# A change to a kernel

A Trainium2 kernel in raw Bass. Each change is traced through the code before it is run; then its result is given, and at the end why.

## The inputs

From the reference program:

~~~python
D_MODEL = 1024
BATCH = 1
SEQ = 256
DEPTH = 1
D_MIX = D_MODEL
ATTN_HEAD_DIM = 64
ATTN_HEADS = (D_MIX // 2) // ATTN_HEAD_DIM
ATTN_KV_HEADS = 2
ATTN_WIDTH = ATTN_HEADS * ATTN_HEAD_DIM
ATTN_KV_WIDTH = ATTN_KV_HEADS * ATTN_HEAD_DIM
WINDOW = 128
BLOCK = 128
ROPE_THETA = 10000.0
GLA_HEADS = 4
GLA_WIDTH = D_MIX - ATTN_WIDTH
GLA_DV = GLA_WIDTH // GLA_HEADS
GLA_DK = GLA_DV // 2
GLA_QK_WIDTH = GLA_HEADS * GLA_DK
GLA_GATE_RANK = 16
GLA_GATE_TAU = 16.0
GLA_CHUNK = 64
D_FF = 2816
PLE_DIM = 256
EPS = 1e-6
IN_SIZES = (ATTN_WIDTH, ATTN_KV_WIDTH, ATTN_KV_WIDTH,
            GLA_QK_WIDTH, GLA_QK_WIDTH, GLA_WIDTH, GLA_GATE_RANK, GLA_WIDTH)
D_IN = sum(IN_SIZES)
DEPTH_2 = 2
N_AB_LAYERS = (DEPTH_2 + 1) // 2
N_C_LAYERS = DEPTH_2 // 2
M_HEADS = 4
M_QK_DIM = 64
M_V_DIM = 128
M_CHUNK = 64
GATE_SOFTCAP = 15.0
G_HEADS = 4
G_K_DIM = 128
G_V_DIM = 128
G_CHUNK = 64
SHORT_CONV = 4
C_HEADS = 8
C_K_DIM = D_MODEL // C_HEADS
C_V_DIM = D_MODEL // C_HEADS
C_CHUNK = 32
def setup_inputs(seed=0):
    out = dict(first_inputs(seed))
    for name, value in second_inputs(seed + 1).items():
        if name != "x":
            out[name + "_2"] = value
    return out
def setup_inputs(seed=0):
    import zlib
    import numpy as np
    out = dict(_drawn_inputs(seed))
    spreads = {}
    factors = {'q_norm': 6.104,
     'k_norm': 5.215,
     'attn_sinks': 31.34,
     'ple_gate_norm': 3.801,
     'ffn_conv_b_2': 2.739}
    for name, (base, spread) in spreads.items():
        noise = np.random.default_rng([zlib.crc32(name.encode()), seed]).standard_normal(out[name].shape)
        drawn = base * np.exp(spread * noise) if base else spread * noise
        out[name] = __import__('jax').numpy.asarray(drawn.astype(out[name].dtype))
    for name, factor in factors.items():
        out[name] = (out[name] * factor).astype(out[name].dtype)
    return out
~~~

## The kernel

This version passes the check below. Parts that the changes do not touch are left out, as marked.

~~~python
from contextlib import ExitStack
import numpy as np
import concourse.bass as bass
from concourse import mybir
F32 = mybir.dt.float32
F32R = mybir.dt.float32r
U32 = mybir.dt.uint32
ALU = mybir.AluOpType
ACT = mybir.ActivationFunctionType
AX_X = mybir.AxisListType.X
P = 128
SEQ = 256
NT = SEQ // P
D = 1024
KC = D // P
F = 2816
FC = F // P
GROUP = 256
GROUPS = F // GROUP
BANK = 512
# ... lines 21 to 23 left out
EPS = 1e-6
# ... lines 25 to 30 left out
def shape_constants():
    j = np.arange(P)[:, None]
    i = np.arange(P)[None, :]
    parts = {"ident": (j == i), "upper": (j <= i)}
# ... lines 35 to 57 left out
    def did(self, engine, name):
        assert name not in self.made, name
        self.count[engine] = self.count.get(engine, 0) + 1
        self.made[name] = (f"{engine}_done", self.count[engine])
        return self.sem(f"{engine}_done"), 1
    def after(self, name):
        if self.numbered is None:
            return self.sem("pe_done"), 1
        s, n = self.numbered[name]
        return self.sem(s), n
def build(nc, A, out, numbered, stop=None):
    const_at, _ = shape_constants()
    ctx = ExitStack()
    with ctx:
        steps = Steps(nc, ctx, numbered)
        after = steps.after
# ... lines 74 to 80 left out
        xh = sb("xh", [P, KC, SEQ], F32R)
        xl = sb("xl", [P, KC, SEQ], F32R)
        hidh = sb("hidh", [P, 2, 2, SEQ], F32R)
        hidl = sb("hidl", [P, 2, 2, SEQ], F32R)
# ... lines 85 to 91 left out
        class Columns:
            def __init__(self, tile):
                self.tile, self.n = tile, 0
            def take(self, n, parts=P):
                a = self.tile[0:parts, self.n:self.n + n]
                self.n += n
                assert self.n <= self.tile.shape[1], self.n
                return a
        few = Columns(small)
        def bank(b, a=0, n=BANK):
            return psum[:, b, a:a + n]
# ... lines 103 to 108 left out
        nrm = arena[:, 11776:13824].rearrange("p (t d) -> p t d", t=NT)
        emb = arena[:, 0:2048].rearrange("p (t d) -> p t d", t=NT)
        sgm = arena[:, 2048:4096].rearrange("p (t d) -> p t d", t=NT)
# ... lines 112 to 114 left out
        lo_done = sem("lo_done")
        used = sem("used")
# ... lines 117 to 119 left out
        hid_lo = sem("hid_lo")
# ... lines 121 to 123 left out
        params = sem("params")
        x_in = [sem(f"x_in{t}") for t in range(NT)]
        ident_in = sem("ident_in")
# ... lines 127 to 140 stand in the diff
            gain_at[name] = (n, counts[n % 2])
        def pool_gain(pool, name):
            n, _ = gain_at[name]
            if n >= 2:
                pool.wait_ge(*after(GAINS[n - 2][2]))
            at = 0
            for v in GAINS[n][1]:
# ... lines 148 to 160 left out
        FFN = SWIGLU + CONVFF
        first_slot, total_slots = {}, 0
        for part, slots in PARTS:
            first_slot[part] = total_slots
            total_slots += slots
        def sp_slot(sp, s, i, shape, parts):
            if not (isinstance(i, int) and s + RING * i < RING):
                sp.wait_ge(lo_done, 2 * (s - RING) + 2 + 2 * RING * i)
# ... lines 169 to 173 left out
        def sp_gate_up(sp, s, i, n, g):
            wg, wu, _ = FFN[n]
# ... lines 176 to 204 left out
        def split_hi(act, p, shape=(4, 512), i=0):
# ... lines 206 to 209 left out
            r, hi, _ = piece_of(p, shape)
            nc.scalar.activation(hi, r, ACT.Copy).then_inc(hi_done, 1)
        def split_lo(dve, p, shape=(4, 512), i=0):
            dve.wait_ge(hi_done, p + 1 + 2 * RING * i)
            r, hi, lo = piece_of(p, shape)
            nc.vector.tensor_tensor(lo, r, hi.bitcast(F32), ALU.subtract).then_inc(lo_done, 1)
        def weights(p, a, b):
            return (whi[:, p % RING, 0:a * b].rearrange("p (a b) -> p a b", a=a),
                    wlo[:, p % RING, 0:a * b].rearrange("p (a b) -> p a b", a=a))
        def three(pe_out, sh, sl, mh, ml, start, stop):
            nc.tensor.matmul(pe_out, sh, mh, start=start, stop=False, skip_group_check=True)
            nc.tensor.matmul(pe_out, sh, ml, start=False, stop=False, skip_group_check=True)
            return nc.tensor.matmul(pe_out, sl, mh, start=False, stop=stop, skip_group_check=True)
        def pe_turn(pe, X, t, b, to, tile, ready):
            pe.wait_ge(*after(ready))
            for c in range(4):
                last = nc.tensor.transpose(bank(to, c * P, P), tile[:, t, b * BANK + c * P:b * BANK + c * P + P], ident)
            last.then_inc(*steps.did("pe", f"{X}.T{t}{b}"))
# ... lines 228 to 230 left out
        def act_turn(act, X, t, b, at):
            src, hi, _ = turned(t, b, at)
            act.wait_ge(*after(f"{X}.T{t}{b}"))
            nc.scalar.activation(hi, src, ACT.Copy).then_inc(*steps.did("act", f"{X}.xh{t}{b}"))
        def dve_turn(dve, X, t, b, at):
            src, hi, lo = turned(t, b, at)
            dve.wait_ge(*after(f"{X}.xh{t}{b}"))
            nc.vector.tensor_tensor(lo, src, hi.bitcast(F32), ALU.subtract).then_inc(*steps.did("dve", f"{X}.xl{t}{b}"))
        half_power = few.take(64)
        def pool_rstd(pool, name, total, n, count, scratch):
            nc.gpsimd.tensor_scalar(scratch, total, 1.0 / count, EPS, ALU.mult, ALU.add)\
                .then_inc(*steps.did("pool", f"{name}.mean"))
            pool.wait_ge(*after(f"{name}.mean"))
            nc.gpsimd.tensor_tensor(scratch, scratch, half_power[:, 0:n], ALU.pow)\
                .then_inc(*steps.did("pool", name))
        ADD = {"ffn0": 0.5, "mix0o": 1.0, "ffn1": 0.5}
        POST = {"abo": "abp", "ffn2": "ffn2p", "hgo": "hgp", "ffn3": "ffn3p"}
# ... lines 248 to 256 stand in the diff
        def product_ready(prev, t, b):
            if (t, b) == (1, 1):
# ... lines 259 to 326 stand in the diff
                nc.vector.tensor_tensor(cut(nrm, t, b), bank(2 * t + b), g[:, b * BANK:b * BANK + BANK], ALU.mult)\
                    .then_inc(*steps.did("dve", f"{prev}.p{t}{b}"))
# ... lines 329 to 404 stand in the diff
        def pe_piece(pe, p, hi, lo, start, i=0, tile=None):
            pe.wait_ge(lo_done, p + 1 + 2 * RING * i)
            wh, wl = weights(p, 1, D)
            for t, b in BANKS:
                if tile in (None, t):
                    tok, col = slice(t * P, t * P + P), slice(b * BANK, b * BANK + BANK)
# ... lines 411 to 428 stand in the diff
                wait_turned(pe, part, 0)
# ... lines 430 to 436 stand in the diff
        def pe_unit(pe, p, rows=(), columns=(), shape=(4, 512), which=(0, 1, 2, 3), tile=None):
            for k in which:
                pe.wait_ge(lo_done, p + k + 1)
                wh, wl = weights(p + k, shape[0] // 2, shape[1])
                for kk in range(2):
                    kc = 2 * k + kk
                    for c0, c1, outs, starts in rows:
                        for t in range(NT) if tile is None else (tile,):
                            tok = slice(t * P, t * P + P)
                            last = three(outs[t], xh[:, kc, tok], xl[:, kc, tok], wh[:, kk, c0:c1], wl[:, kk, c0:c1],
# ... lines 447 to 450 left out
                if tile != 0:
                    last.then_inc(used, 1)
# ... lines 453 to 455 left out
        def splits(split, eng, p, shape=(4, 512), which=(0, 1, 2, 3)):
            for k in which:
                split(eng, p + k, shape)
        def pe_gate_up(pe, n, g, q, p, i):
            if not isinstance(g, int) or n * GROUPS + g >= 2:
                pe.wait_ge(hid_lo, g + n * GROUPS - 1)
            for k in range(4):
                if isinstance(g, int) and g == 0 and k % 2 == 0:
                    wait_turned(pe, f"ffn{n}", k // 2)
                pe.wait_ge(lo_done, p + k + 1 + 2 * RING * i)
                wh, wl = weights(p + k, 2, 512)
                for kk in range(2):
                    kc = 2 * k + kk
                    for c in range(2):
                        for j in range(2):
                            col = slice(256 * j + 128 * c, 256 * j + 128 * c + 128)
# ... lines 472 to 474 left out
                last.then_inc(used, 1)
        def pe_down(pe, n, g, q, p, i):
            pe.wait_ge(hid_lo, g + n * GROUPS + 1)
            for c in range(2):
                pe_piece(pe, p + c, hidh[:, q, c, :], hidl[:, q, c, :], False, i)
        def pe_ffn(pe, n):
# ... lines 481 to 484 left out
            for b in range(4):
                nc.tensor.matmul(bank(b), zero_r[:, :], xh[:, 0:2, :], start=True, stop=True, skip_group_check=True)
            def body(i):
                for half in range(2):
                    q = p + 4 + 6 * half
                    pe_gate_up(pe, n, i * 2 + half + 1, (half + 1) % 2, q, i)
                    pe_down(pe, n, i * 2 + half, half, q + 4, i)
            ffn_loop(pe, body)
# ... lines 493 to 504 stand in the diff
            G0 = n * GROUPS
            first = isinstance(g, int) and g == 0
            act.wait_ge(used, p + 2 * RING * i - (0 if first else 2))
# ... lines 508 to 516 left out
            act.wait_ge(conv_all, g + (G0 - 2 * GROUPS) + 1)
# ... lines 518 to 520 left out
        def dve_hidden(dve, n, g, q, i):
# ... lines 522 to 527 left out
            dve.wait_ge(conv_mid, g + (G0 - 2 * GROUPS) + 1)
            for k, done in ((1, conv_one), (0, conv_all)):
                if k == 0:
                    dve.wait_ge(conv_one, g + (G0 - 2 * GROUPS) + 1)
# ... lines 532 to 549 left out
        def act_ffn(act, n, following):
            p = 2 * first_slot[f"ffn{n}"]
            def body(i):
                for half in range(2):
                    q, g = p + 4 + 6 * half, i * 2 + half
                    early = 4 if isinstance(g, int) and g == 0 else 2
# ... lines 556 to 575 left out
            tail_splits(13)
            act_hid_hi(act, n, g, 0, b + 16, 0)
# ... lines 578 to 584 stand in the diff
                for half in range(2):
                    q, g = p + 4 + 6 * half, i * 2 + half
                    early = 4 if isinstance(g, int) and g == 0 else 2
                    for k in range(early):
                        split_lo(dve, q + k, i=i)
                    dve_hidden(dve, n, g, half, i)
                    for k in range(early, 4):
# ... lines 592 to 607 left out
            tail_splits(13)
            dve_hid_lo(dve, n, g, 0)
# ... lines 610 to 616 stand in the diff
            if st in ("ple", "ab"):
                first_pieces(split, eng, st, (4, 5))
        def first_pieces(split, eng, st, which):
            for k in which if st in stages else ():
                if st in ("ple", "ab"):
                    first, shape = (2 * first_slot["emb"], (2, D)) if st == "ple" else (2 * first_slot["ab"], (8, 16))
                    split(eng, first + k, shape if k < 2 else (4, 512) if st == "ab" else (2, D))
                else:
                    split(eng, 2 * first_slot[st] + k)
# ... lines 626 to 692 left out
        def dve_a_sums(dve):
            sq = sqa.rearrange("p (t n) -> p t n", t=NT)
            ss = a_ss.rearrange("p (t k) -> p t k", t=NT)
# ... lines 696 to 698 left out
        def dve_a_rows(dve):
# ... lines 700 to 716 left out
            for name, n, out_, heads in (("k", kn, kr, 2), ("q", qn, qr, 8)):
# ... lines 718 to 721 left out
                lo, hi = slice(0, 32), slice(32, 64)
# ... lines 723 to 927 left out
        def dve_level_l(dve, X, n, half, q, k, e, l, ready=()):
# ... lines 929 to 1106 left out
        def dve_mix0(dve):
# ... lines 1108 to 1139 left out
            for t in range(NT):
                dve_turn(dve, "mix0o", t, 1, 6 + t)
            out_splits(split_lo, dve, "mix0o", (7,))
            first_pieces(split_lo, dve, "ffn1", (0, 1))
        def pe_turn_p(pe):
            for c in range(2):
                for t in range(NT):
                    last = nc.tensor.transpose(bank(6, c * 256 + t * P, P), p_rows[:, t, c * P:c * P + P], ident)
# ... lines 1148 to 1158 stand in the diff
            p = 2 * first_slot["emb"]
            for c in range(2):
                pe.wait_ge(lo_done, p + c + 1)
# ... lines 1162 to 1168 stand in the diff
            pe_out_last(pe, "ple")
        def made(t):
            return psum[:, 4 + 2 * t:6 + 2 * t, :]
        def act_ple(act):
            total = emb_sums[0]
            act.wait_ge(used, 2 * first_slot["ple"])
            for t in range(NT):
                nc.scalar.activation(rows(sgm[:, t, :]), made(t), ACT.Square, accum_out=total[:, t:t + 1])\
# ... lines 1177 to 1183 stand in the diff
            for t in range(NT):
                pool.wait_ge(*after(f"emb.ss{t}"))
                pool_rstd(pool, f"emb.r{t}", total[:, t:t + 1], 1, D, r[:, t:t + 1])
        def dve_ple(dve):
            _, r = emb_sums
            g = gain_of(dve, "emb")
            for t in range(NT):
                dve.wait_ge(*after(f"emb.r{t}"))
# ... lines 1192 to 1198 stand in the diff
        Y = {"dk": arena[:, 0:1024], "dq": arena[:, 1024:2048], "dv": arena[:, 2048:3072], "mqk": arena[:, 8192:9216]}
        krow, qrow, vb = arena[:, 3072:4096], arena[:, 4096:5120], arena[:, 5120:6144]
        kb, kbT, kT2, qT2 = arena[:, 6144:7168], arena[:, 7168:8192], arena[:, 0:1024], arena[:, 1024:2048]
# ... lines 1202 to 1223 left out
        def pe_conv_unit(pe, name, ready=()):
# ... lines 1225 to 1228 left out
        def act_conv_first(act, name):
            act.wait_ge(used, ab_p[name] + 4)
            b = conv_banks(name)
            for c in range(4):
                last = nc.scalar.activation(Y[name][:, c * 256:c * 256 + 256], bank(b[c // 2], (c % 2) * 256, 256), ACT.Identity,
                                            scale=conv_tap(name, 3, c))
            last.then_inc(*steps.did("act", f"{name}.c3"))
        def dve_conv_rest(dve, name):
            b = conv_banks(name)
            for k in (2, 1, 0):
                dve.wait_ge(*after(f"{name}.c{k + 1}"))
                lag = 3 - k
                for c in range(4):
                    y = Y[name][:, c * 256 + lag:c * 256 + 256]
                    last = nc.vector.scalar_tensor_tensor(y, bank(b[c // 2], (c % 2) * 256, 256 - lag), conv_tap(name, k, c), y,
                                                          ALU.mult, ALU.add)
                last.then_inc(*steps.did("dve", f"{name}.c{k}"))
        def act_conv_silu(act, name):
            act.wait_ge(*after(f"{name}.c0"))
# ... lines 1248 to 1254 stand in the diff
                        for kk in range(4):
                            kc = 4 * m + kk
                            tok = slice(t * P, t * P + P)
                            last = three(bank(7, t * 16, 16), xh[:, kc, tok], xl[:, kc, tok], wh[:, kk, :], wl[:, kk, :],
                                         start=(kc == 0 and t == 0), stop=(kc == KC - 1))
                        if t == 1:
                            last.then_inc(used, 1)
                pe_unit(pe, ab_p["mv"], rows=[(0, 512, [bank(0), bank(1)], (True, True))], which=(k,), tile=t)
            pe_between(pe, "ab", piece)
            pe_conv_unit(pe, "mqk")
        def dve_gates(dve):
            dve.wait_ge(used, ab_p["small"] + 2)
            z, src = by_t(gz), bank(7, 0, 32).rearrange("p (t n) -> p t n", t=NT)
            b = spread["ab_m_gate_bias_2"].unsqueeze(1).broadcast_to([P, NT, 8])
            nc.vector.tensor_tensor(z[:, :, 0:8], src[:, :, 0:8], b, ALU.add).then_inc(*steps.did("dve", "gate.if"))
            dt = spread["ab_g_dt_bias_2"].unsqueeze(1).broadcast_to([P, NT, 4])
            nc.vector.tensor_tensor(z[:, :, 8:12], src[:, :, 8:12], dt, ALU.add).then_inc(*steps.did("dve", "gate.a"))
            nc.vector.tensor_copy(z[:, :, 12:16], src[:, :, 12:16]).then_inc(*steps.did("dve", "gate.b"))
        def act_gates(act):
            act.wait_ge(*after("gate.b"))
            nc.scalar.activation(by_t(gth), by_t(gz)[:, :, 0:8], ACT.Tanh, scale=1.0 / 15.0).then_inc(*steps.did("act", "gate.th"))
# ... lines 1276 to 1279 left out
            nc.scalar.activation(e[:, :, 4:8], e[:, :, 4:8], ACT.Exp, scale=-1.0).then_inc(*steps.did("act", "gate.ea"))
            nc.scalar.activation(e[:, :, 0:4], by_t(gcap)[:, :, 4:8], ACT.Exp, scale=-1.0).then_inc(*steps.did("act", "gate.ef"))
# ... lines 1282 to 1768 left out
        h_at, h_cross = (arena[:, 9216:10240], hq[0]), arena[:, 10240:10752]
        h_sil = (arena[:, 10752:11776], hk[0])
# ... lines 1771 to 1777 stand in the diff
        H_BANK = {0: 0, 1: 4, 2: 2, 3: 6, 4: 2, 5: 6, 6: 6, 7: 2}
        LEVEL_BANK = (0, 4)
        O_BANK = (2, 6)
        LEVEL_ORDER = [8, 0, 1, 2, 3, 4, 5, 6, 7]
        LEAD = 2
        AFTER = [1, 1, 1, 2, 1, 2, 1, 1, 2, 1, 1, 1, 2, 1, 2, 2, 0, 0]
        H_STEPS = [(u, n) for u in range(2) for n in LEVEL_ORDER]
        def pieces_after(g):
            first = LEAD + sum(AFTER[:g])
# ... lines 1787 to 1789 left out
        def dve_bounds(dve):
            nc.vector.tensor_tensor(lb_d, lb_logits[:, 8:16], lb_logits[:, 0:8], ALU.subtract).then_inc(*steps.did("dve", "lb.d"))
        def act_bounds(act):
            act.wait_ge(*after("lb.d"))
            nc.scalar.activation(lb, lb_d, ACT.Sigmoid).then_inc(*steps.did("act", "lb.s"))
            nc.scalar.activation(rest, lb_d, ACT.Sigmoid, scale=-1.0).then_inc(*steps.did("act", "lb.rest"))
# ... lines 1796 to 1798 left out
        def act_h_forget(act, u):
            act.wait_ge(used, hu(HF[u]) + 4)
            f = wide2(H_BANK[HF[u]])
            nc.scalar.activation(hb[u], f, ACT.Sigmoid).then_inc(*steps.did("act", f"hf{u}.s"))
            nc.scalar.activation(hk[u], f, ACT.Sigmoid, scale=-1.0).then_inc(*steps.did("act", f"hf{u}.k"))
# ... lines 1804 to 1806 left out
            for x in range(4):
                t = slice(x * SEQ, x * SEQ + SEQ)
                col = slice(4 * u + x, 4 * u + x + 1)
# ... lines 1810 to 1892 left out
        def dve_h_exponents(dve, m):
            u, n = divmod(m, 8)
            ready = [f"hb{u}{x}" for x in range(4)] + ([f"h{(m - 2) // 8}.l{(m - 2) % 8}"] if m >= 2 else [])
            dve_level_x(dve, f"h{u}", n, ALL_LEVELS[n], hb[u], h_e[u][n % 2], ready)
        def dve_h_decayed(dve, m):
            u, n = divmod(m, 8)
            if m >= 2:
                v, k = divmod(m - 2, 8)
                ready = [f"h{v}.P{k}"]
            else:
                ready = []
# ... lines 1904 to 1917 left out
        def act_h_square(act, u):
            act.wait_ge(*after(f"h{u}.O"))
            b = O_BANK[u]
            nc.scalar.activation(by_t(h_sq[u]), psum[:, b:b + 2, :], ACT.Square).then_inc(*steps.did("act", f"ho{u}.sq"))
        def act_h_rstd(act, u):
            act.wait_ge(*after(f"ho{u}.ss"))
            nc.scalar.activation(h_r[u], h_ss[u], ACT.Ln, scale=1.0 / P, bias=eps_col).then_inc(*steps.did("act", f"ho{u}.lr"))
            act.wait_ge(*after(f"ho{u}.lr"))
            nc.scalar.activation(h_r[u], h_r[u], ACT.Exp, scale=-0.5).then_inc(*steps.did("act", f"ho{u}.r"))
        def dve_h_sums(dve, u):
            dve.wait_ge(*after(f"ho{u}.sq"))
            nc.vector.tensor_reduce(h_ss[u], h_sq[u].rearrange("p (k d) -> p k d", d=P), AX_X, ALU.add).then_inc(*steps.did("dve", f"ho{u}.ss"))
        def dve_h_out_gain(dve, u):
# ... lines 1931 to 1933 left out
            nc.vector.tensor_tensor(mix[:, :, 512 * u:512 * u + 512], psum[:, b:b + 2, :],
                                    g[:, 512 * u:512 * u + 512].unsqueeze(1).broadcast_to([P, NT, 512]), ALU.mult)\
                .then_inc(*steps.did("dve", "hg.last" if u else "ho0.g"))
        def dve_h_out_gate(dve, u, t):
            dve.wait_ge(*after("hg.last" if u else "ho0.g"))
# ... lines 1939 to 1942 left out
                last = nc.vector.scalar_tensor_tensor(m, m, h_r[u][:, 4 * t + x:4 * t + x + 1], tok_head(h_sil[u])(t, x),
                                                      ALU.mult, ALU.mult)
# ... lines 1945 to 1952 stand in the diff
                    pe.wait_ge(*after("hs1"))
                    for t in range(NT):
                        pe_turn(pe, "hgo", t, 0, 6 + t, mix, f"hgo.m0{t}")
# ... lines 1956 to 2084 left out
        def pool_params(pool):
# ... lines 2086 to 2102 left out
            for dst, src in loads:
                pool.dma_start(dst, src).then_inc(params, 16)
# ... lines 2105 to 2121 left out
                at += n
            last.then_inc(*steps.did("dve", "params"))
        STAGES = ["ffn0", "mix0", "ffn1", "ple", "ab", "ffn2", "hg", "ffn3"]
# ... lines 2125 to 2131 stand in the diff
        def _(sp):
            sp.dma_start(h[:, 0, :], A["x"][0, 0:P, :]).then_inc(x_in[0], 16)
            for st in stages:
                if st.startswith("ffn"):
                    sp_ffn(sp, int(st[3]))
                elif st == "mix0":
                    sp_mix0(sp)
                else:
                    for part in {"ple": ("emb", "ple"), "ab": ("ab", "abo"), "hg": ("hg", "hgo")}[st]:
# ... lines 2141 to 2143 left out
            for t, b in BANKS:
                sp.wait_ge(*after(f"{last}.h{t}{b}"))
                sp.dma_start(cut(o, t, b), cut(h, t, b)).then_inc(out_sem, 16)
            sp.wait_ge(out_sem, 64)
        @block.gpsimd
        def _(pool):
            nc.gpsimd.memset(half_power, -0.5).then_inc(*steps.did("pool", "half_power"))
            gains = iter([g[0] for g in GAINS])
            next_gain(pool, gains)
            pool.wait_ge(*after("half_power"))
            for prev, st in steps_of:
# ... lines 2155 to 2166 left out
                if st == "ple":
# ... lines 2168 to 2170 left out
                if st == "ab":
                    pool_ab(pool, gains)
                if st == "hg":
                    pool_hg(pool, gains)
# ... lines 2175 to 2180 stand in the diff
                if st and st.startswith("ffn"):
                    act_ffn(act, int(st[3]), following[st])
                if st == "mix0":
                    act_mix0(act)
                if st == "ple":
                    act_ple(act)
                if st == "ab":
                    act_ab(act)
                if st == "hg":
                    act_hg(act)
        @block.vector
        def _(dve):
            nc.vector.memset(zero_r[:, :].bitcast(F32), 0.0).then_inc(*steps.did("dve", "zero_r"))
            nc.vector.memset(ones, 1.0).then_inc(*steps.did("dve", "ones"))
            nc.vector.memset(eps_col, EPS).then_inc(*steps.did("dve", "eps_col"))
# ... lines 2196 to 2209 left out
        def _(pe):
# ... lines 2211 to 2224 left out
def kernel(**inputs):
# ... lines 2226 to 2231 left out
    def program(numbered):
        nc = _bacc.Bacc("TRN2", target_bir_lowering=False, num_devices=1)
        A = {name[3:]: nc.dram_tensor(name, a.shape, _mybir.dt.from_np(a.dtype), kind="ExternalInput").ap()
# ... lines 2235 to 2237 left out
    _, numbering = program(None)
    nc, _ = program(numbering)
    r = _run(nc, [arrays], core_ids=[0])
    return r.results[0]["out_0"]
~~~

## The check

Each version is built for the chip and then run in the instruction-level simulator with its race detector on. The run must end, and the outputs must be finite and agree with the reference within bounds. A version can fail by a data race, a semaphore race, a deadlock, NaN or inf, wrong values, a read of memory that it has not written, or a refusal by the build. The simulator fills memory that was never written with NaN and refuses most reads of bytes that still belong to an earlier tile. The race detector takes semaphore waits and drains, with what follows from them, as order. Queue order serves between TensorE's matmuls and transposes, except in the row-tile case below; on another engine it does not order a compute instruction's write after an earlier compute instruction's read, whatever the distance. It also counts as data races, when nothing orders them, two engines on one PSUM bank and 32-partition quadrant, reads included; two matmuls from different row tiles of one tiling mode into one bank and quadrant; and two Pool instructions in which different Q7 cores both read or both write the same 16 partitions, the cores being counted from each operand's start partition. A wait on an engine's compute instruction covers its earlier compute instructions. Most reads of SBUF or PSUM bytes last written under another tensor's name are refused, padding included.

## Change 1, to the kernel above

~~~diff
--- before.py
+++ after.py
@@ -127,14 +127,14 @@
         gains_in = [sem(f"gain_in{n}") for n in range(2)]
         out_sem = sem("stored")
         ng = A["norm_gains_2"]
-        GAINS = [("ffn0", [A["ffn1_norm"][0]], "ffn0.w11"), ("mix0", [A["mix_norm"][0]], "mix0.w11"),
-                 ("ffn1", [A["ffn2_norm"][0]], "ffn1.w11"), ("emb", [A["ple_norm"][0]], "emb.e1"),
-                 ("ple", [A["ple_gate_norm"][0]], "ple.w11"),
-                 ("ab", [ng[0, 0]], "ab.w11"), ("abh", [A["ab_m_norm_2"][0], A["ab_g_norm_2"][0]], "ab.last"),
+        GAINS = [("ffn0", [A["ffn1_norm"][0]], "ffn0.n11"), ("mix0", [A["mix_norm"][0]], "mix0.n11"),
+                 ("ffn1", [A["ffn2_norm"][0]], "ffn1.n11"), ("emb", [A["ple_norm"][0]], "emb.e1"),
+                 ("ple", [A["ple_gate_norm"][0]], "ple.n11"),
+                 ("ab", [ng[0, 0]], "ab.n11"), ("abh", [A["ab_m_norm_2"][0], A["ab_g_norm_2"][0]], "ab.last"),
                  ("abp", [ng[0, 1]], "abo.p11"),
-                 ("ffn2", [ng[0, 2]], "ffn2.w11"), ("ffn2p", [ng[0, 3]], "ffn2.p11"),
-                 ("hg", [ng[1, 0]], "hg.w11"), ("hgh", [A["c_norm_2"][0]], "hg.last"), ("hgp", [ng[1, 1]], "hgo.p11"),
-                 ("ffn3", [ng[1, 2]], "ffn3.w11"), ("ffn3p", [ng[1, 3]], "ffn3.p11")]
+                 ("ffn2", [ng[0, 2]], "ffn2.n11"), ("ffn2p", [ng[0, 3]], "ffn2.p11"),
+                 ("hg", [ng[1, 0]], "hg.n11"), ("hgh", [A["c_norm_2"][0]], "hg.last"), ("hgp", [ng[1, 1]], "hgo.p11"),
+                 ("ffn3", [ng[1, 2]], "ffn3.n11"), ("ffn3p", [ng[1, 3]], "ffn3.p11")]
         gain_at, counts = {}, [0, 0]
         for n, (name, parts, last_use) in enumerate(GAINS):
             counts[n % 2] += 16 * len(parts)
@@ -248,9 +248,10 @@
         TILE_FIRST = ("mix0", "ple", "ab")
         BANKS = [(t, b) for t in range(NT) for b in range(2)]
         sums = {}
+        eps_col, few_exp = few.take(1), few.take(1)
         def row_sums(X):
             if X not in sums:
-                sums[X] = (few.take(4), few.take(NT), few.take(NT))
+                sums[X] = (few.take(4), few.take(NT))
             return sums[X]
         def cut(tile, t, b):
             return tile[:, t, b * BANK:b * BANK + BANK]
@@ -259,68 +260,113 @@
                 return used, 2 * (first_slot[prev] + dict(PARTS)[prev])
             return after(f"{prev}.acc{t}{b}")
         def act_squares(act, src, total, t, b, done):
-            nc.scalar.activation(cut(nrm, t, b), src, ACT.Square, accum_out=total[:, 2 * t + b:2 * t + b + 1])\
+            nc.scalar.activation(cut(nrm, t, b), src, ACT.Square, scale=float(D) ** -0.5, accum_out=total[:, 2 * t + b:2 * t + b + 1])\
                 .then_inc(*steps.did("act", done))
         def act_between(act, prev, X):
+            post = prev in POST
             def product_squares(t, b):
-                if prev in POST:
-                    act.wait_ge(*product_ready(prev, t, b))
-                    act_squares(act, bank(2 * t + b), row_sums(prev)[0], t, b, f"{prev}.ps{t}{b}")
-            for t, b in BANKS[:3]:
-                product_squares(t, b)
-            if prev == "ple":
-                for t, b in BANKS:
-                    act.wait_ge(*product_ready(prev, t, b))
-                    nc.scalar.activation(cut(sgm, t, b), bank(2 * t + b), ACT.Sigmoid).then_inc(*steps.did("act", f"ple.g{t}{b}"))
-            if X is None:
+                act.wait_ge(*product_ready(prev, t, b))
+                act_squares(act, bank(2 * t + b), row_sums(prev)[0], t, b, f"{prev}.ps{t}{b}")
+            def gate(t, b):
+                act.wait_ge(*product_ready(prev, t, b))
+                nc.scalar.activation(cut(sgm, t, b), bank(2 * t + b), ACT.Sigmoid).then_inc(*steps.did("act", f"ple.g{t}{b}"))
+            def squares(t, b):
+                wait_h(act, prev, t, b)
+                act_squares(act, cut(h, t, b), row_sums(X)[0], t, b, f"{X}.ss{t}{b}")
+            def turn(t, b):
+                act_turn(act, X, t, b, 2 * t + b)
+            if prev not in ("x", "ple"):
+                nc.scalar.activation(few_exp, eps_col, ACT.Exp)
+            if post:
+                product_squares(0, 0)
+                product_squares(0, 1)
+                act_rstd(act, prev, "ps", 0)
+                if X:
+                    squares(0, 0)
+                    squares(0, 1)
+                    act_rstd(act, X, "ss", 0)
+                product_squares(1, 0)
                 product_squares(1, 1)
-                return
-            total, _, r = row_sums(X)
-            def squares(t):
-                for b in range(2):
-                    wait_h(act, prev, t, b)
-                    act_squares(act, cut(h, t, b), total, t, b, f"{X}.ss{t}{b}")
-            def scale(t, b):
-                act.wait_ge(*after(f"{X}.r{t}"))
-                act.wait_ge(*after(f"{X}.w{t}{b}"))
-                nc.scalar.activation(cut(nrm, t, b), cut(nrm, t, b), ACT.Identity, scale=r[:, t:t + 1])\
-                    .then_inc(*steps.did("act", f"{X}.n{t}{b}"))
-            product_squares(1, 1)
-            squares(0)
-            scale(0, 0)
-            scale(0, 1)
-            squares(1)
-            act_turn(act, X, 0, 0, 0)
-            act_turn(act, X, 0, 1, 1)
-            more_pieces(split_hi, act, X)
-            for b in range(2):
-                scale(1, b)
-            for b in range(2):
-                act_turn(act, X, 1, b, 2 + b)
+                act_rstd(act, prev, "ps", 1)
+                if X:
+                    turn(0, 0)
+                    turn(0, 1)
+                    squares(1, 0)
+                    squares(1, 1)
+                    act_rstd(act, X, "ss", 1)
+            elif X in TILE_FIRST:
+                if prev == "ple":
+                    gate(0, 0)
+                    gate(0, 1)
+                squares(0, 0)
+                squares(0, 1)
+                if prev != "ple":
+                    act_rstd(act, X, "ss", 0)
+                if prev == "ple":
+                    gate(1, 0)
+                first_pieces(split_hi, act, X, (2,))
+                if prev != "ple":
+                    squares(1, 0)
+                turn(0, 0)
+                if prev == "ple":
+                    gate(1, 1)
+                if X == "ple":
+                    act.wait_ge(used, 2 * first_slot["ple"])
+                turn(0, 1)
+                if prev == "ple":
+                    squares(1, 0)
+                first_pieces(split_hi, act, X, (3,))
+                squares(1, 1)
+                if prev != "ple":
+                    act_rstd(act, X, "ss", 1)
+                more_pieces(split_hi, act, X)
+            else:
+                squares(0, 0)
+                squares(0, 1)
+                act_rstd(act, X, "ss", 0)
+                squares(1, 0)
+                if prev == "x":
+                    squares(1, 1)
+                    act_rstd(act, X, "ss", 1)
+                turn(0, 0)
+                turn(0, 1)
+                if prev != "x":
+                    squares(1, 1)
+                    act_rstd(act, X, "ss", 1)
+            if X:
+                turn(1, 0)
+                turn(1, 1)
         def wait_h(eng, prev, t, b):
             if prev == "x":
                 if b == 0:
                     eng.wait_ge(x_in[t], 16)
             else:
                 eng.wait_ge(*after(f"{prev}.h{t}{b}"))
+        def act_rstd(act, part, ss, t):
+            total, r = row_sums(part)
+            m = r[:, t:t + 1]
+            act.wait_ge(*after(f"{part}.{ss}{t}0"))
+            nc.scalar.activation(m, total[:, 2 * t:2 * t + 1], ACT.Identity, bias=eps_col).then_inc(*steps.did("act", f"{part}.{ss}m{t}"))
+            act.wait_ge(*after(f"{part}.{ss}{t}1"))
+            act.wait_ge(*after(f"{part}.{ss}m{t}"))
+            nc.scalar.activation(m, total[:, 2 * t + 1:2 * t + 2], ACT.Ln, bias=m).then_inc(*steps.did("act", f"{part}.{ss}n{t}"))
+            act.wait_ge(*after(f"{part}.{ss}n{t}"))
+            nc.scalar.activation(m, m, ACT.Exp, scale=-0.5).then_inc(*steps.did("act", f"{part}.{ss}r{t}"))
         def pool_between(pool, prev, X):
-            for part, ss in ((prev, "ps"), (X, "ss")):
-                if (ss == "ps" and prev not in POST) or part is None:
-                    continue
-                total, mean, r = row_sums(part)
-                for t in range(NT):
-                    m = mean[:, t:t + 1]
-                    pool.wait_ge(*after(f"{part}.{ss}{t}0"))
-                    nc.gpsimd.tensor_scalar(m, total[:, 2 * t:2 * t + 1], 1.0 / D, EPS, ALU.mult, ALU.add)\
-                        .then_inc(*steps.did("pool", f"{part}.{ss}m{t}"))
-                    pool.wait_ge(*after(f"{part}.{ss}{t}1"))
-                    pool.wait_ge(*after(f"{part}.{ss}m{t}"))
-                    nc.gpsimd.tensor_scalar(m, total[:, 2 * t + 1:2 * t + 2], 1.0 / D, m, ALU.mult, ALU.add)\
-                        .then_inc(*steps.did("pool", f"{part}.{ss}n{t}"))
-                    pool.wait_ge(*after(f"{part}.{ss}n{t}"))
-                    nc.gpsimd.tensor_tensor(r[:, t:t + 1], m, half_power[:, 0:1], ALU.pow)\
-                        .then_inc(*steps.did("pool", f"{part}.{'pr' if ss == 'ps' else 'r'}{t}"))
+            if prev != "ple":
+                return
+            total, r = row_sums(X)
+            for t in range(NT):
+                m = r[:, t:t + 1]
+                pool.wait_ge(*after(f"{X}.ss{t}0"))
+                nc.gpsimd.tensor_scalar(m, total[:, 2 * t:2 * t + 1], EPS, None, ALU.add).then_inc(*steps.did("pool", f"{X}.ssm{t}"))
+                pool.wait_ge(*after(f"{X}.ss{t}1"))
+                pool.wait_ge(*after(f"{X}.ssm{t}"))
+                nc.gpsimd.tensor_tensor(m, m, total[:, 2 * t + 1:2 * t + 2], ALU.add).then_inc(*steps.did("pool", f"{X}.ssn{t}"))
+                pool.wait_ge(*after(f"{X}.ssn{t}"))
+                nc.gpsimd.tensor_tensor(m, m, half_power[:, 0:1], ALU.pow).then_inc(*steps.did("pool", f"{X}.ssr{t}"))
         def dve_between(dve, prev, X):
+            post = prev in POST
             def product_gain(t, b):
                 g = gain_of(dve, POST[prev])
                 dve.wait_ge(*after(f"{prev}.ps{t}{b}"))
@@ -329,76 +375,113 @@
             def gated(t, b):
                 dve.wait_ge(*after(f"ple.g{t}{b}"))
                 nc.vector.tensor_tensor(cut(sgm, t, b), cut(sgm, t, b), cut(emb, t, b), ALU.mult).then_inc(*steps.did("dve", f"ple.m{t}{b}"))
-            def prepare(t):
-                for b in range(2):
-                    if prev in POST:
-                        product_gain(t, b)
-                    if prev == "ple":
-                        gated(t, b)
-            def add(t):
-                for b in range(2):
-                    hh = cut(h, t, b)
-                    if prev in ADD:
-                        dve.wait_ge(*product_ready(prev, t, b))
-                        last = nc.vector.scalar_tensor_tensor(hh, bank(2 * t + b), ADD[prev], hh, ALU.mult, ALU.add)
-                    elif prev in POST:
-                        dve.wait_ge(*after(f"{prev}.pr{t}"))
-                        dve.wait_ge(*after(f"{prev}.p{t}{b}"))
-                        last = nc.vector.scalar_tensor_tensor(hh, cut(nrm, t, b), row_sums(prev)[2][:, t:t + 1], hh, ALU.mult, ALU.add)
-                    elif prev == "ple":
-                        dve.wait_ge(*after(f"ple.m{t}{b}"))
-                        last = nc.vector.tensor_tensor(hh, hh, cut(sgm, t, b), ALU.add)
-                    else:
-                        continue
-                    last.then_inc(*steps.did("dve", f"{prev}.h{t}{b}"))
-            def gained(t, b):
+            def add(t, b):
+                hh = cut(h, t, b)
+                if prev in ADD:
+                    dve.wait_ge(*product_ready(prev, t, b))
+                    last = nc.vector.scalar_tensor_tensor(hh, bank(2 * t + b), ADD[prev], hh, ALU.mult, ALU.add)
+                elif post:
+                    dve.wait_ge(*after(f"{prev}.psr{t}"))
+                    dve.wait_ge(*after(f"{prev}.p{t}{b}"))
+                    last = nc.vector.scalar_tensor_tensor(hh, cut(nrm, t, b), row_sums(prev)[1][:, t:t + 1], hh, ALU.mult, ALU.add)
+                else:
+                    gated(t, b)
+                    dve.wait_ge(*after(f"ple.m{t}{b}"))
+                    last = nc.vector.tensor_tensor(hh, hh, cut(sgm, t, b), ALU.add)
+                last.then_inc(*steps.did("dve", f"{prev}.h{t}{b}"))
+            def normed(t, b):
                 g = gain_of(dve, X)
-                dve.wait_ge(*after(f"{X}.ss{t}{b}"))
-                nc.vector.tensor_tensor(cut(nrm, t, b), cut(h, t, b), g[:, b * BANK:b * BANK + BANK], ALU.mult)\
-                    .then_inc(*steps.did("dve", f"{X}.w{t}{b}"))
-            prepare(0)
-            add(0)
-            if X is None:
-                prepare(1)
-                add(1)
+                dve.wait_ge(*after(f"{X}.ssr{t}"))
+                nc.vector.scalar_tensor_tensor(cut(nrm, t, b), cut(h, t, b), row_sums(X)[1][:, t:t + 1],
+                                               g[:, b * BANK:b * BANK + BANK], ALU.mult, ALU.mult)\
+                    .then_inc(*steps.did("dve", f"{X}.n{t}{b}"))
+            def turn(t, b):
+                dve_turn(dve, X, t, b, 2 * t + b)
+            if post:
+                product_gain(0, 0)
+                product_gain(0, 1)
+                add(0, 0)
+                add(0, 1)
+                if X:
+                    normed(0, 0)
+                    normed(0, 1)
+                product_gain(1, 0)
+                add(1, 0)
+                product_gain(1, 1)
+                add(1, 1)
+                if X:
+                    turn(0, 0)
+            elif X in TILE_FIRST:
+                add(0, 0)
+                add(0, 1)
+                normed(0, 0)
+                normed(0, 1)
+                add(1, 0)
+                first_pieces(split_lo, dve, X, (2,))
+                turn(0, 0)
+                add(1, 1)
+                turn(0, 1)
+                normed(1, 0)
+                normed(1, 1)
+                first_pieces(split_lo, dve, X, (3,))
+                more_pieces(split_lo, dve, X)
+                turn(1, 0)
+                turn(1, 1)
                 return
-            if prev == "x":
-                gained(0, 0)
-                gained(0, 1)
-                gained(1, 0)
-                gained(1, 1)
+            elif prev == "x":
+                normed(0, 0)
+                normed(0, 1)
+                normed(1, 0)
+                normed(1, 1)
                 for t, b in BANKS:
-                    dve_turn(dve, X, t, b, 2 * t + b)
+                    turn(t, b)
                 return
-            if prev in POST or prev == "ple":
-                prepare(1)
-            gained(0, 0)
-            gained(0, 1)
-            add(1)
-            if X in TILE_FIRST:
-                dve_turn(dve, X, 0, 0, 0)
-                dve_turn(dve, X, 0, 1, 1)
-            gained(1, 0)
-            gained(1, 1)
-            if X not in TILE_FIRST:
-                dve_turn(dve, X, 0, 0, 0)
-                dve_turn(dve, X, 0, 1, 1)
-            more_pieces(split_lo, dve, X)
-            dve_turn(dve, X, 1, 0, 2)
-            dve_turn(dve, X, 1, 1, 3)
-        def pe_between(pe, X, piece=None):
+            else:
+                add(0, 0)
+                add(0, 1)
+                normed(0, 0)
+                normed(0, 1)
+                add(1, 0)
+                add(1, 1)
+                turn(0, 0)
+            if X:
+                normed(1, 0)
+                normed(1, 1)
+                turn(1, 0)
+                turn(0, 1)
+                turn(1, 1)
+        EARLY_TURN = {"ffn0": 2, "mix0o": 2, "ffn1": 2, "ple": 3}
+        def pe_turn_first(pe, X):
             for b in range(2):
                 pe_turn(pe, X, 0, b, b, nrm, f"{X}.n0{b}")
-            if piece:
-                pe.wait_ge(*after(f"{X}.xl01"))
-                for k in range(3):
-                    piece(0, k)
+        def pe_turn_second(pe, X):
             for b in range(2):
                 pe_turn(pe, X, 1, b, 2 + b, nrm, f"{X}.n1{b}")
+        def pe_between(pe, X, piece=None):
+            prev = dict((st, p) for p, st in steps_of)[X]
+            if prev not in EARLY_TURN:
+                pe_turn_first(pe, X)
+            if X == "ple":
+                pe_turn_second(pe, X)
+                pe.wait_ge(*after("ple.xl01"))
+                for k in range(4):
+                    piece(0, k)
+                wait_turned(pe, X, 1)
+                for k in range(4):
+                    piece(1, k)
+                return
+            if piece:
+                pe.wait_ge(*after(f"{X}.xl00"))
+                piece(0, 0)
+                piece(0, 1)
+                pe.wait_ge(*after(f"{X}.xl01"))
+                piece(0, 2)
+            pe_turn_second(pe, X)
             if piece:
                 piece(0, 3)
-                wait_turned(pe, X, 1)
                 for k in range(4):
+                    if k % 2 == 0:
+                        wait_turned(pe, X, k // 2)
                     piece(1, k)
         def wait_turned(pe, X, b):
             pe.wait_ge(*after(f"{X}.xl1{b}"))
@@ -411,18 +494,30 @@
                     last = three(bank(2 * t + b), hi[:, tok], lo[:, tok], wh[:, 0, col], wl[:, 0, col], start=start, stop=False)
             if tile != 0:
                 last.then_inc(used, 1)
-        def pe_last_pieces(pe, X, p, parts, start=False):
-            for t, b in BANKS:
+        def pe_last_pieces(pe, X, p, parts, split=(), ready={}):
+            following = dict(steps_of).get(X)
+            early = EARLY_TURN.get(X) if following else None
+            rest = [n for n in range(len(parts)) if n not in split]
+            order = [(0, b, n) for b in range(2) for n in split]
+            order += [(0, b, n) for b in range(2) for n in rest]
+            order += [(1, b, n) for b in range(2) for n in range(len(parts))]
+            waited = set()
+            for t, b, n in order:
+                if n not in waited:
+                    waited.add(n)
+                    if n in ready:
+                        pe.wait_ge(*ready[n])
+                    pe.wait_ge(lo_done, p + n + 1)
+                if (t, b, n) == (1, 1, early):
+                    pe_turn_first(pe, following)
+                hi, lo = parts[n]
                 tok, col = slice(t * P, t * P + P), slice(b * BANK, b * BANK + BANK)
-                for n, (hi, lo) in enumerate(parts):
-                    if (t, b) == (0, 0):
-                        pe.wait_ge(lo_done, p + n + 1)
-                    wh, wl = weights(p + n, 1, D)
-                    last = three(bank(2 * t + b), hi[:, tok], lo[:, tok], wh[:, 0, col], wl[:, 0, col],
-                                 start=(start and n == 0), stop=(n == len(parts) - 1))
-                    if (t, b) == (1, 1):
-                        last.then_inc(used, 1)
-                if (t, b) != (1, 1):
+                wh, wl = weights(p + n, 1, D)
+                last = three(bank(2 * t + b), hi[:, tok], lo[:, tok], wh[:, 0, col], wl[:, 0, col],
+                             start=False, stop=(n == len(parts) - 1))
+                if (t, b) == (1, 1):
+                    last.then_inc(used, 1)
+                elif n == len(parts) - 1:
                     last.then_inc(*steps.did("pe", f"{X}.acc{t}{b}"))
         def pe_out(pe, part, k, tile=None):
             if k == 0 and tile is None:
@@ -430,7 +525,7 @@
             pe_piece(pe, 2 * first_slot[part] + k, xh[:, k, :], xl[:, k, :], k == 0, tile=tile)
         def pe_out_last(pe, part):
             wait_turned(pe, part, 1)
-            first = 6 if part == "ple" else 4
+            first = 4
             for k in range(4, first):
                 pe_out(pe, part, k)
             pe_last_pieces(pe, part, 2 * first_slot[part] + first, [(xh[:, k, :], xl[:, k, :]) for k in range(first, 8)])
@@ -493,12 +588,12 @@
             b = tail_at(p)
             for m in range(2):
                 pe_gate_up(pe, n, GROUPS - 2 + m, 1 - m, b + 4 * m, 0)
-            for m in range(2):
-                pe_down(pe, n, GROUPS - 3 + m, m, b + 8 + 2 * m, 0)
+            pe_down(pe, n, GROUPS - 3, 0, b + 8, 0)
+            pe.wait_ge(hid_lo, n * GROUPS + GROUPS - 1)
             if n == 1:
                 pe_turn_p(pe)
-            pe.wait_ge(hid_lo, n * GROUPS + GROUPS)
-            pe_last_pieces(pe, X, b + 12, [(hidh[:, 0, c, :], hidl[:, 0, c, :]) for c in range(2)])
+            pe_last_pieces(pe, X, b + 10, [(hidh[:, q, c, :], hidl[:, q, c, :]) for q in (1, 0) for c in range(2)],
+                           split=(0, 1), ready={2: (hid_lo, n * GROUPS + GROUPS)})
         def tail_at(p):
             return p + 4 + 6 * (GROUPS - 3)
         def act_hidden(act, n, g, q, p, i):
@@ -578,7 +673,6 @@
             first_pieces(split_hi, act, following, (0, 1))
             if n == 1:
                 act_turn_p(act)
-            first_pieces(split_hi, act, following, (2,) if n == 2 else (2, 3))
         def dve_ffn(dve, n, following):
             p = 2 * first_slot[f"ffn{n}"]
             def body(i):
@@ -610,7 +704,6 @@
             first_pieces(split_lo, dve, following, (0, 1))
             if n == 1:
                 dve_turn_p(dve)
-            first_pieces(split_lo, dve, following, (2,) if n == 2 else (2, 3))
         def rows(a):
             return a.rearrange("p (b n) -> p b n", b=2)
         def more_pieces(split, eng, st):
@@ -1148,11 +1241,11 @@
             last.then_inc(*steps.did("pe", "emb.T"))
         def act_turn_p(act):
             act.wait_ge(*after("emb.T"))
-            act.wait_ge(used, 2 * (first_slot["emb"] - 1))
-            nc.scalar.activation(hidh[:, 1], bank(6).rearrange("p (c t) -> p c t", c=2), ACT.Copy).then_inc(*steps.did("act", "emb.xh"))
+            act.wait_ge(used, tail_at(2 * first_slot["ffn1"]) + 8)
+            nc.scalar.activation(xh[:, 4:6, :], bank(6).rearrange("p (c t) -> p c t", c=2), ACT.Copy).then_inc(*steps.did("act", "emb.xh"))
         def dve_turn_p(dve):
             dve.wait_ge(*after("emb.xh"))
-            nc.vector.tensor_tensor(hidl[:, 1], bank(6).rearrange("p (c t) -> p c t", c=2), hidh[:, 1].bitcast(F32), ALU.subtract)\
+            nc.vector.tensor_tensor(xl[:, 4:6, :], bank(6).rearrange("p (c t) -> p c t", c=2), xh[:, 4:6, :].bitcast(F32), ALU.subtract)\
                 .then_inc(*steps.did("dve", "emb.xl"))
         def pe_ple(pe):
             pe.wait_ge(*after("emb.xl"))
@@ -1162,7 +1255,7 @@
                 wh, wl = weights(p + c, 1, D)
                 for t, b in BANKS:
                     tok, col = slice(t * P, t * P + P), slice(b * BANK, b * BANK + BANK)
-                    last = three(bank(4 + 2 * t + b), hidh[:, 1, c, tok], hidl[:, 1, c, tok], wh[:, 0, col], wl[:, 0, col],
+                    last = three(bank(4 + 2 * t + b), xh[:, 4 + c, tok], xl[:, 4 + c, tok], wh[:, 0, col], wl[:, 0, col],
                                  start=(c == 0), stop=(c == 1))
                 last.then_inc(used, 1)
             pe_between(pe, "ple", lambda t, k: pe_out(pe, "ple", k, tile=t))
@@ -1177,7 +1270,7 @@
                     .then_inc(*steps.did("act", f"emb.ss{t}"))
             out_splits(split_hi, act, "ple", range(4, 8))
             act.wait_ge(*after("emb.ss1"))
-            first_pieces(split_hi, act, "ab", (0, 1, 2, 3))
+            first_pieces(split_hi, act, "ab", (0, 1))
         emb_sums = few.take(NT), few.take(NT)
         def pool_ple(pool):
             total, r = emb_sums
@@ -1192,7 +1285,7 @@
                 nc.vector.scalar_tensor_tensor(rows(emb[:, t, :]), made(t), r[:, t:t + 1], rows(g), ALU.mult, ALU.mult)\
                     .then_inc(*steps.did("dve", f"emb.e{t}"))
             out_splits(split_lo, dve, "ple", (4, 5, 6, 7))
-            first_pieces(split_lo, dve, "ab", (0, 1, 2, 3))
+            first_pieces(split_lo, dve, "ab", (0, 1))
         ab_p = {"small": 2 * first_slot["ab"]}
         for n, name in enumerate(("mv", "mqk", "dk", "dq", "dv", "mo", "dg")):
             ab_p[name] = ab_p["small"] + 2 + 4 * n
@@ -1248,7 +1341,7 @@
             nc.scalar.activation(Y[name], Y[name], ACT.Silu).then_inc(*steps.did("act", f"{name}.y"))
         def pe_ab_first(pe):
             def piece(t, k):
-                if k == 0:
+                if k == (0 if t else 2):
                     for m in range(2):
                         pe.wait_ge(lo_done, ab_p["small"] + m + 1)
                         wh, wl = weights(ab_p["small"] + m, 4, 16)
@@ -1771,7 +1864,6 @@
         h_sq = (hk[0], arena[:, 6144:7168])
         lb_d, lb, rest = (few.take(8) for _ in range(3))
         h_ss, h_r = (few.take(8), few.take(8)), (few.take(8), few.take(8))
-        eps_col = few.take(1)
         wide2 = lambda b: psum[:, b:b + 2, :].rearrange("p b n -> p (b n)")
         hu = lambda n: piece_at("hg", n)
         HF, HQ, HV, HG = (0, 2), (1, 3), (4, 7), (5, 6)
@@ -1945,8 +2037,9 @@
             last.then_inc(*steps.did("dve", f"hgo.m{u}{t}"))
         def pe_hg(pe):
             pe_between(pe, "hg")
-            wait_turned(pe, "hg", 1)
             for p in range(hu(0), hu(2) + LEAD):
+                if p in (hu(0), hu(0) + 2):
+                    wait_turned(pe, "hg", (p - hu(0)) // 2)
                 pe_h_piece(pe, p)
             for g in range(len(H_STEPS)):
                 if g == 16:
@@ -2125,7 +2218,7 @@
         stages = STAGES[:STAGES.index(stop) + 1] if stop else STAGES
         ENDS = dict(zip(STAGES, ["ffn0", "mix0o", "ffn1", "ple", "abo", "ffn2", "hgo", "ffn3"]))
         steps_of = list(zip(["x"] + [ENDS[st] for st in stages], stages + [None]))
-        LATE = {"x": (0, 1, 2, 3), "mix0o": (2, 3), "abo": (2, 3), "ffn2": (3,), "hgo": (2, 3)}
+        LATE = {"x": (0, 1, 2, 3), "mix0o": (2, 3), "abo": (2, 3), "ffn2": (2, 3), "hgo": (2, 3)}
         following = dict(zip(stages, stages[1:] + [None]))
         block = ctx.enter_context(nc.Block())
         @block.sync
@@ -2175,6 +2268,7 @@
         @block.scalar
         def _(act):
             act_loads(act)
+            act.wait_ge(*after("eps_col"))
             for prev, st in steps_of:
                 act_between(act, prev, st)
                 first_pieces(split_hi, act, st, LATE.get(prev, ()))
~~~

### Trace

1. The diff, in order.
   - `GAINS` last uses become `.n11`.
   - `eps_col` moves up and `few_exp` is added; `row_sums` drops one column pair.
   - `act_squares` gains `scale=float(D) ** -0.5`.
   - `act_between`, `pool_between` and `dve_between` are rewritten and `act_rstd` is added (nrm, h, the r columns, banks 0-3).
   - `EARLY_TURN`, `pe_turn_first` and `pe_turn_second` are added and `pe_between` is reordered (banks 0-3).
   - `pe_last_pieces` takes a new order over four pieces, with `split` and `ready`; `pe_out_last` keeps four pieces for every part.
   - The ffn tail merges the last two downs.
   - The `emb` transpose moves from hidh/hidl[:,1] to xh/xl[:,4:6].
   - `first_pieces` and `LATE` counts move.
   - In `pe_ab_first` the "small" product runs at `k == (0 if t else 2)`.
   - `pe_hg` splits its wait in two.

2. Gains: does `X.n11` always exist and cover the last read? Every branch with an X reaches `normed(1, 1)`, which alone reads the second half of g for tile 1, and the DVE count covers the earlier `normed` calls. `pool.wait_ge(*after(GAINS[n - 2][2]))` therefore holds the refill.

3. Reciprocal root on ScalarE. `act_rstd` writes m = total0+eps, waits its own `m` step, takes Ln with `bias=m`, waits, then Exp with scale -0.5. That gives (s0+s1+eps)^-0.5, with the mean coming from the Square scale. `eps_col` is written on VectorE and `act.wait_ge(*after("eps_col"))` precedes. `few_exp` is rewritten at several junctions, but self-waits on act steps lie between. The pool form for prev == "ple" adds eps, then total1, then takes pow, each step waited. `ffn2` and `ffn3` share row_sums between "ss" and "ps"; the later write follows the products, hence the earlier `normed` reads.

4. Post branch, X = ffn2. Act: squares of products (0,*), psr0, then `squares(0,0)` waits h00. DVE: product_gain, add, then normed waits ssr0. Act then does products (1,*) and psr1, then turns of tile 0 on T00. DVE has issued n00 and n01 before waiting psr1, so PE can turn. `squares(1,0)` waits h10, which precedes `turn(0,0)` on DVE. There is no cycle. DVE ends with xl10, xl01, xl11; `wait_turned(..., 0)` needs xl00 and xl10, both earlier in the count.

5. The ffn tail. The body advances 12 pieces per trip and splits wait by `2 * RING * i`, so RING is 6. Parts are hid q=1 at b+10, b+11 and q=0 at b+12, b+13; group 9 is q=1 and group 10 is q=0, matching the old assignment. `hid_lo` at G-1 precedes part 0 and `ready` holds part 2 for G. Could group 10's hidden wait for `used` above b+10, which now rises only after it? The body of `act_hid_hi` is left out; its hazard is the reader of hidh q=0, group 8 at b+8 and b+9, satisfied at b+10. Nothing printed shows a cycle.

6. Early turns. In ffn0, at (1,1,2), PE waits mix0.n00 and n01, which need acc00, acc01, h00, h01 and ssr0, all earlier. Split 2 of the follower needs the ring slot of b+10, released by `used` at (1,1,0). Banks 0 and 1 were read by h00/h01 before n00/n01. For ple the turn falls at (1,1,3); the remaining product reads xh[:,7,128:256], while `turn(0,*)` writes columns 0:128. The bytes are disjoint.

7. emb in xh[:,4:6]. Its write waits `used` for b+8, so all gate-up reads are complete. ple's `turn(0, 1)` overwrites chunks 4-7 only after `act.wait_ge(used, 2 * first_slot["ple"])`, which the emb matmuls raise before `pe_between`. This access is ordered.

8. ple `pe_between`: `xl01` is waited before tile 0 reuses banks 0-1, and `wait_turned(pe, X, 1)` before tile 1 reuses 2-3. That closes both.

9. ab through `pe_between` with a piece. The first trip waits `xl00`, then runs piece(0,0) and piece(0,1). With t=0 and k=0 the small condition is `0 == 2`, false. `pe_unit` reads kc 0-1, then 2-3, tile 0, covered by xl00; the output is bank 0, already drained. Then `xl01`, then piece(0,2): the small product runs over kc 0-7, tile 0, covered.

10. Second tile, ab. The loop is `if k % 2 == 0: wait_turned(pe, X, k // 2)` followed by `piece(1, k)`. At k=0 only `ab.xl10` is waited. In `piece(1, 0)` the test `k == (0 if t else 2)` is true, so the small product runs: m=0,1 and kk=0..3, `kc = 4 * m + kk`, giving kc 0 to 7. At m=1 PE reads `xh[:, kc, tok]` and `xl[:, kc, tok]` for kc 4-7, tokens 128:256. Those bytes come from `turn(1, 1)`: act writes hi at `ab.xh11`, DVE writes lo at `ab.xl11`.

11. Does another wait cover xl11? Inside the piece there is only `pe.wait_ge(lo_done, ab_p["small"] + m + 1)`. On DVE the ab branch issues splits (2), (3) and `more_pieces`, then `turn(1, 0)`, then `turn(1, 1)`, so lo_done precedes both turns. piece(0,3) waits lo_done for an mv piece, also split before the turns. Waiting xl10 covers earlier DVE steps and xh10, not the later xh11 or xl11. `wait_turned(pe, X, 1)` comes only at k=2. The removed code held `wait_turned(pe, X, 1)` before every tile-1 piece; that wait is gone from this place. Semaphores alone order separate engines, as the Trainium skill states in its architecture page, so nothing orders these reads after the writes.

12. Remaining: `pe_hg` waits the first half before hu(0) and the second before hu(0)+2. With two chunks per piece, that matches kc 0-3 and 4-7. The body of mix0's piece is left out.

13. Weighing: the ab small product for tile 1 reads unordered halves of xh and xl on every schedule, since no semaphore links them. The detector should report a data race there before any wrong value matters. The unseen hidden-tail wait is a lesser risk. The forecast is a data race.

Verdict before the run: it fails with a data race (chance of passing: 6 in 100).

### Result

The version failed with a data race.

~~~text
RaceCondition: Single-core race (core 0)
READ(xh) without proper synchronization with prior op WRITE(xh) which is Activation instruction #342, but this READ is only synchronized with Activation instructions through #341.
Prior Instruction I-1622 : ACT Activation wait:S[pe_done]>=59 out=[dt.float32r@xh_set+1152:[[2048, 128], [256, 4], [1, 128]]] in=[dt.float32@psum_set+1536:[[4096, 128], [1, 512]], 0, 1, 0] func=ActivationFunctionType.Copy  update:S[act_done]++1
Current Instruction I-7953 :  PE Matmult wait:S[lo_done]>=172 out=[dt.float32@psum_set+3600:[[4096, 128], [1, 16]]] in=[dt.float32r@whi_set+3072:[[6144, 128], [1, 16]], dt.float32r@xh_set+1152:[[2048, 128], [1, 128]]] start_tensor_calc=False stop_tensor_calc=False tile_size=(128, 128) tile_position=(0, 0) 
~~~

## Trying a fix

Steps 10 and 11 found this fault: `xh_set+1152` is chunk 4, token 128; `psum_set+3600` is bank 7, tile 1's columns; `lo_done` 172 is the wait at m=1. ACT #342 is the `ab` `turn(1, 1)` write, while waiting for `ab.xl10` reaches only #341.

~~~diff
--- before.py
+++ after.py
@@ -1344,4 +1344,6 @@
                 if k == (0 if t else 2):
                     for m in range(2):
+                        if t == 1 and m == 1:
+                            wait_turned(pe, "ab", 1)
                         pe.wait_ge(lo_done, ab_p["small"] + m + 1)
                         wh, wl = weights(ab_p["small"] + m, 4, 16)
~~~

The wait for `ab.xl11` orders chunks 4 to 7 after both writes, since `dve_turn` waits for `ab.xh11`. `pe_turn_second` precedes `piece(1, 0)`, so the wait adds no cycle. Keeping the small product at k=0 leaves the order of the `used` increments, on which `dve_gates` relies, unchanged. The risk is a later fault in `abo`, `ffn2`, `hg` or `ffn3` that this one hid; the printed waits there look complete. Chance of passing: 81 in 100.

The patched version failed with a data race.

~~~text
PsumBankConflict: PSUM bank conflict (core 0): PE WRITE(psum) and the earlier DVE READ(psum) both use PSUM bank 1, partitions 0-31, and nothing orders them: the earlier instruction is DVE instruction #777 and engine PE is only synchronized with DVE instructions through #776. Two engines may not access one 2048-byte PSUM bank within the same 32-partition quadrant at the same time, reads included and whether or not their bytes overlap (here partitions 0-127 on DVE and 0-127 on PE): the bank is one single-ported RAM per partition and the hardware does not arbitrate. On trn2 the NEFF runs to completion and NRT reports TRAINIUM_NC_ERROR_TYPE_PSUM_COLLISION (NRT_EXEC_COMPLETED_WITH_ERR, code 1004), a colliding read can return corrupted data and a colliding Activation or DVE write is mostly dropped; measured for every pairing of a PE write, an Activation read or write and a DVE read or write in one block, clean across quadrants and across banks. Order the two with a semaphore wait, or put them on different banks. (neuron-cc's scheduler fences such pairs, in a pass concourse does not run; Ti
~~~

### A second try, on top of the first

The `xh` race is gone, and another fault that it hid now shows; the first repair stands. PE writes bank 1 while ordered only through DVE #776, and the unordered bank 1 read is #777. This is likely `hg`. In `dve_between` the post branch ends with `xl10`, `xl01`, `xl11`, and `turn(0, 1)` reads bank 1. The changed `pe_hg` waits only for `hg.xl10` before `hu(0)`, whose output is banks 0 and 1 by `H_BANK[0]` and `wide2`. The removed full `wait_turned(pe, "hg", 1)` had covered `xl01`. A repair can put a wait for `hg.xl01` before the first piece; the chunk split can stay. The `ffn` start shares this DVE order, but `ffn1` ran past it. The message is cut after "Ti".

~~~diff
--- before.py
+++ after.py
@@ -2040,4 +2040,5 @@
         def pe_hg(pe):
             pe_between(pe, "hg")
+            pe.wait_ge(*after("hg.xl01"))
             for p in range(hu(0), hu(2) + LEAD):
                 if p in (hu(0), hu(0) + 2):
~~~

`hg.xl01` is the DVE step directly after `hg.xl10`, so PE gains exactly the missing order and bank 1 is free before `hu(0)`. The first transposes are issued before this wait, and neither ScalarE nor VectorE needs an `hg` product to reach `xl01`, so no cycle arises. `hg.xl11` still precedes `hu(0) + 2`. The risks are that the bank belongs to an unprinted place instead, or that a later fault in `hg` or `ffn3` remains. Chance of passing: 84 in 100.

The patched version passed the check.

The run bears out both waits together; the second patch was not tested alone, and the patched version was not run on a chip. Both cure their faults. The second gives up overlap of the first `hg` piece with `xl01`; issuing `turn(0, 1)` before `turn(1, 0)` on VectorE would put `xl01` under the wait for `xl10` as well (not run). That piece's output banks were inferred, as `pe_h_piece` is left out. The first forecast's "look complete" was false: `pe_hg` lacked `xl01`.

## Why change 1 failed

A PE read must be ordered after another engine's writes of the same bytes; the first message reports a read that was not. Before the change `wait_turned(pe, X, 1)` stood ahead of every tile-1 piece and so also ahead of the small product.

The second message adds a rule about the bank rather than the data: two engines may not access one PSUM bank and quadrant, reads included, unless something orders them. Here the PE write had to come after the VectorE read, which still needed the transposed values. In `pe_hg` the full wait stood before the first piece. Splitting it by chunks left out `xl01`, which reads a bank that the first piece writes. The same change also moved `turn(0, 1)` behind `turn(1, 0)` on VectorE; in the old order a wait for `xl10` would have covered `xl01`.

A chip would be exposed too: the Trainium skill's architecture page calls unsynchronised access by independent engines a real hazard. The small product could use stale halves, and the first `hg` piece could collide with the read of bank 1 by `turn(0, 1)` or overwrite what it still has to read (not run).

The trace in hindsight. Step 10 decided it, naming chunks 4-7, tokens 128:256 and `ab.xh11`; step 11 excluded the other waits.

Step 12 is thin. It compares only chunks, not banks, and does not take up the unprinted body of `pe_h_piece`. Step 4 had already listed the order `xl10`, `xl01`, `xl11`, but it was not carried over to `hg`, where the first piece follows a wait for `xl10` alone. The ab race stopped the first run before that fault could show; the second run showed a bank conflict, and the wait for `hg.xl01` removed it.

Step 5's doubt about the hidden tail did not come true: the patched version keeps those tail lines unchanged and passes.

To carry over. When one wait for a transposed operand is split into halves, list the chunks each following product reads, including any side product tied to the first piece, and match every chunk to the half already waited for. Then list the PSUM banks each product writes, and check that every earlier access of each bank by another engine is ordered before the write.
